# A change to a kernel

A Trainium2 kernel in Tile. Each change is traced through the code before it is run; then its result is given, and at the end why.

## The inputs

From the reference program:

~~~python
D_MODEL = 1024
BATCH = 1
SEQ = 1024
DEPTH = 1
CHUNK = 64
EPS = 1e-6
N_BRANCH = 2
CONV_DIM = D_MODEL
CONV_WIDTH = 3
SSM_EXPAND = 2
D_SSM = SSM_EXPAND * D_MODEL
SSM_HEAD_DIM = 64
SSM_HEADS = D_SSM // SSM_HEAD_DIM
SSM_GROUPS = 8
SSM_STATE = 128
SSM_CONV_WIDTH = 4
SSM_CONV_DIM = D_SSM + 2 * SSM_GROUPS * SSM_STATE
DT_MIN = 1e-3
DT_MAX = 1e-1
D_FF = 4 * D_MODEL
N_MOD = 6
kernel_name = "hybrid_shortconv_ssd_gated_trunk"
_drawn_inputs = setup_inputs
def setup_inputs(seed: int = 0) -> dict:
    key = jax.random.key(seed)
    ks = jax.random.split(key, 24)
    d_proj = sum(proj_sizes())
    f32 = jnp.float32
    def nrm(k, shape, scale):
        return jax.random.normal(k, shape, f32) * scale
    dt0 = jnp.exp(jax.random.uniform(ks[10], (DEPTH, SSM_HEADS), f32,
                                     np.log(DT_MIN), np.log(DT_MAX)))
    dt_bias = dt0 + jnp.log(-jnp.expm1(-dt0))
    return {
        "x": nrm(ks[0], (BATCH, SEQ, D_MODEL), 1.0),
        "c": nrm(ks[1], (BATCH, D_MODEL), 1.0),
        "w_ada": nrm(ks[2], (DEPTH, D_MODEL, N_MOD * D_MODEL), 0.5 * D_MODEL ** -0.5),
        "b_ada": nrm(ks[3], (DEPTH, N_MOD * D_MODEL), 0.02),
        "ln1": 1.0 + nrm(ks[4], (DEPTH, D_MODEL), 0.1),
        "ln2": 1.0 + nrm(ks[5], (DEPTH, D_MODEL), 0.1),
        "w_in": nrm(ks[6], (DEPTH, D_MODEL, d_proj), D_MODEL ** -0.5),
        "conv_w": nrm(ks[7], (DEPTH, CONV_WIDTH, CONV_DIM), CONV_WIDTH ** -0.5),
        "ssm_conv_w": nrm(ks[8], (DEPTH, SSM_CONV_WIDTH, SSM_CONV_DIM), SSM_CONV_WIDTH ** -0.5),
        "ssm_conv_b": nrm(ks[9], (DEPTH, SSM_CONV_DIM), 0.01),
        "dt_bias": dt_bias,
        "a_log": jnp.log(jax.random.uniform(ks[11], (DEPTH, SSM_HEADS), f32, 1.0, 16.0)),
        "d_skip": 1.0 + nrm(ks[12], (DEPTH, SSM_HEADS), 0.1),
        "ssm_norm_w": 1.0 + nrm(ks[13], (DEPTH, D_SSM), 0.1),
        "w_conv_out": nrm(ks[14], (DEPTH, CONV_DIM, D_MODEL), CONV_DIM ** -0.5),
        "w_ssm_out": nrm(ks[15], (DEPTH, D_SSM, D_MODEL), D_SSM ** -0.5),
        "w_o": nrm(ks[16], (DEPTH, D_MODEL, D_MODEL), D_MODEL ** -0.5),
        "w_up": nrm(ks[17], (DEPTH, D_MODEL, D_FF), D_MODEL ** -0.5),
        "w_down": nrm(ks[18], (DEPTH, D_FF, D_MODEL), D_FF ** -0.5),
        "final_norm": 1.0 + nrm(ks[19], (D_MODEL,), 0.1),
    }
def setup_inputs(seed=0):
    import zlib
    import numpy as np
    out = dict(_drawn_inputs(seed))
    spreads = {}
    factors = {'ssm_conv_b': 8.0, 'd_skip': 7.332, 'ssm_norm_w': 3.407}
    for name, (base, spread) in spreads.items():
        noise = np.random.default_rng([zlib.crc32(name.encode()), seed]).standard_normal(out[name].shape)
        drawn = base * np.exp(spread * noise) if base else spread * noise
        out[name] = __import__('jax').numpy.asarray(drawn.astype(out[name].dtype))
    for name, factor in factors.items():
        out[name] = (out[name] * factor).astype(out[name].dtype)
    return out
~~~

## The kernel

This version passes the check below. Parts that the changes do not touch are left out, as marked.

~~~python
import contextlib
import concourse.bass as bass
import concourse.tile as tile
from concourse import mybir
from concourse.masks import make_identity, make_upper_triangular
F32 = mybir.dt.float32
F32R = mybir.dt.float32r
I32 = mybir.dt.int32
AF = mybir.ActivationFunctionType
ALU = mybir.AluOpType
PSUM = bass.MemoryType.PSUM
DRAM = bass.MemoryType.DRAM
P = 128
T = 1024
H = 512
KT = 8
NH = 32
NG = 8
NC_ = 8
EPS = 1e-6
RSQRT_SEED = 0x5F3759DF
NYE = 4
PARTS = ((0, 512, (1, 4, 6)), (512, 256, (1, 3, 4, 6)), (768, 256, (2, 5)))
LN1, LN2, FNORM = 0, 8, 16
CONVW = 24
SCW = CONVW + 24
SCB = SCW + 128
SNW = SCB + 32
BADA = SNW + 16
DSK = BADA + 48
NPAR = DSK + 16
def hybrid_trunk(tc, xT, par, hrows, crow, wada1, wada2, win, wdt, wco, wso, wo, wup, wdt_, wdn, out):
    nc = tc.nc
    pe, act, dve, pool, sp = nc.tensor, nc.scalar, nc.vector, nc.gpsimd, nc.sync
    def tt(o, a, b, op, eng=dve):
        return eng.tensor_tensor(out=o, in0=a, in1=b, op=op)
    def stt(o, a, s, b, op0, op1):
        return dve.scalar_tensor_tensor(out=o, in0=a, scalar=s, in1=b, op0=op0, op1=op1)
    def tsc(o, a, s1, s2, op0, op1, eng=dve):
        return eng.tensor_scalar(out=o, in0=a, scalar1=s1, scalar2=s2, op0=op0, op1=op1)
    hs = [slice(0, H), slice(H, T)]
    cp = tc.alloc_tile_pool(name="const", bufs=1)
    wp = tc.alloc_tile_pool(name="weights", bufs=4)
    dp = tc.alloc_tile_pool(name="scratch", bufs=1, space=DRAM)
    cp2 = tc.alloc_tile_pool(name="const2", bufs=1, side="right")
    mm = tc.alloc_tile_pool(name="mm", bufs=4, space=PSUM)
    prm = cp.tile([P, NPAR], F32, name="prm")
    ident = cp.tile([P, P], F32, name="ident")
    tri = cp.tile([P, P], F32, name="tri")
    ones = cp.tile([P, P], F32, name="ones")
    onec = cp.tile([P, P], F32R, name="onec")
    mcol = cp.tile([P, 48], F32, name="mcol")
    s1c = cp.tile([P, 8], F32, name="s1c")
    s2c = cp.tile([P, 8], F32, name="s2c")
    g1c = cp.tile([P, 8], F32, name="g1c")
    cp.tile([P, 24], F32, name="lpad")
    dcs = cp2.tile([P, 64], F32, name="dc")
    rp = tc.alloc_tile_pool(name="rpad", bufs=1, side="right")
    rp.tile([P, 24], F32, name="rpad")
    gl_d = dp.tile([16, P, T], F32, name="gl_d")
    y_d = dp.tile([16, P, T], F32, name="y_d")
    at_d = dp.tile([8, P, T], F32, name="at_d")
    s_d = dp.tile([8, P, T], F32, name="s_d")
    ac_d = dp.tile([NH, T], F32, name="ac_d")
    ssq_d = dp.tile([NG, T], F32, name="ssq_d")
    rst_d = dp.tile([NG, T], F32, name="rst_d")
    x1_d = dp.tile([8, P, T], F32, name="x1_d")
    hid_d = dp.tile([8, P, T], F32, name="hid_d")
    op_d = dp.tile([3, 4, P, 7, H], F32, name="op_d")
    z_d = dp.tile([16, P, T], F32, name="z_d")
    yc_d = dp.tile([8, P, T], F32, name="yc_d")
    def load_raw(src):
        raw = wp.tile([P, T], F32, name="wraw", bufs=3)
        sp.dma_start(raw, src)
        return raw
    def load_w(src, raw=None, eng=dve):
        if raw is None:
            raw = load_raw(src)
        hi = wp.tile([P, T], F32R, name="whi")
        act.copy(hi, raw)
        lo = wp.tile([P, T], F32R, name="wlo")
        tt(lo, raw, hi.bitcast(F32), ALU.subtract, eng=eng)
        return hi, lo
    def split(hi, lo, src):
        act.copy(hi, src)
        tt(lo, src, hi.bitcast(F32), ALU.subtract)
    def shift_split(hi, lo, src, col):
        act.activation(hi, src, AF.Identity, bias=col)
        return stt(lo, src, col, hi.bitcast(F32), ALU.add, ALU.subtract)
    last_mm = [None]
    def mm3(outs, wh, wl, xh, xl, start, stop):
        for o, h_, l_ in zip(outs, xh, xl):
            pe.matmul(o, lhsT=wh, rhs=h_, start=start, stop=False)
            pe.matmul(o, lhsT=wh, rhs=l_, start=False, stop=False)
        for o, h_ in zip(outs, xh):
            last_mm[0] = pe.matmul(o, lhsT=wl, rhs=h_, start=False, stop=stop)
    def proj(w, xh, xl, nk=KT, base=0, halves=(0, 1), width=H):
        wh, wl = w
        ps = [mm.tile([P, H], F32, name="mm")[:, :width] for _ in halves]
        for k in range(nk):
            c0 = base + k * P
            mm3(ps, wh[:, c0:c0 + P], wl[:, c0:c0 + P], [xh[k][h] for h in halves], [xl[k][h] for h in halves],
                k == 0, k == nk - 1)
        return ps
    def gtile(g):
        return 40 + 6 * g
    def tops_of(x4, c2, dc):
        t11, t12, t21, t22 = x4
        tt(t11, t12, t11, ALU.subtract)
        stt(t12, t22, dc, t12, ALU.add, ALU.subtract)
        stt(t22, t22, c2, t11, ALU.add, ALU.subtract)
        stt(t21, t21, c2, t22, ALU.add, ALU.subtract)
        return t11, t22, t12, t21
    def strassen_pair(tp_, w0, w1, X, evac, keep=True):
        a, b, c, d = [mm.tile([P, H], F32, name="mm") for _ in range(4)]
        r0, r1 = load_raw(w0), load_raw(w1)
        k1, k2 = hs
        def prod(o, w, i, x, first, last):
            for k in range(4):
                s_ = slice(i * H + k * P, i * H + k * P + P)
                for j, (l_, r_) in enumerate(((w[0], x[k][0]), (w[0], x[k][1]), (w[1], x[k][0]))):
                    last_mm[0] = pe.matmul(o, lhsT=l_[:, s_], rhs=r_, start=first and k == j == 0,
                                           stop=k == 3 and j == 2, skip_group_check=True)
        def wsplit(src, n=T):
            hi = wp.tile([P, T], F32R, name="whi")[:, :n]
            act.copy(hi, src)
            lo = wp.tile([P, T], F32R, name="wlo")[:, :n]
            tt(lo, src, hi.bitcast(F32), ALU.subtract)
            return hi, lo
        wa = wsplit(r0)
        s12 = tp_.tile([P, T], F32, name="s12", bufs=1)
        s34 = tp_.tile([P, T], F32, name="s34", bufs=1)
        tt(s12[:, k1], r1[:, k1], r1[:, k2], ALU.add)
        tt(s12[:, k2], s12[:, k1], r0[:, k1], ALU.subtract)
        w12 = wsplit(s12)
        tt(s34[:, k1], r0[:, k1], r1[:, k1], ALU.subtract)
        tt(s34[:, k2], r0[:, k2], s12[:, k2], ALU.subtract)
        w34 = wsplit(s34)
        wb = wsplit(r1[:, k2], H)
        cu, cq = [tp_.tile([P, H], F32, name=n) for n in ("cu", "cq")]
        prod(a, wa, 0, X["11"], True, False)
        act.copy(cu, a)
        prod(b, w12, 1, X["T2"], True, True)
        tt(cu, b, cu, ALU.add)
        prod(c, w12, 0, X["T1"], True, False)
        tt(cq, c, cu, ALU.add)
        prod(d, w34, 0, X["T3"], True, False)
        tt(cq, d, cq, ALU.add)
        evac(1, 1, cq)
        prod(a, wa, 1, X["21"], False, True)
        evac(0, 0, a)
        prod(c, w34, 1, X["22"], False, True)
        cy = tp_.tile([P, H], F32, name="cy") if keep else cq
        tt(cy, c, cu, ALU.add)
        evac(0, 1, cy)
        prod(d, wb, 0, X["T4"], False, True)
        tt(cu, d, cu, ALU.add)
        evac(1, 0, cu)
    def rsqrt_eps(tp, src, scale, shape, tag):
        if shape[1] <= 8:
            n = shape[1]
            a = tp.tile([P, 32], F32, name=tag)
            m, r, t = a[:, 0:n], a[:, n:2 * n], a[:, 2 * n:3 * n]
        else:
            m, r, t = [tp.tile(shape, F32, name=tag + i) for i in "mrt"]
        tsc(m, src, scale, EPS, ALU.mult, ALU.add)
        ri = r.bitcast(I32)
        tsc(ri, m.bitcast(I32), -0.5, RSQRT_SEED, ALU.mult, ALU.add)
        for _ in range(3):
            tt(t, r, r, ALU.mult)
            stt(t, t, -0.5, m, ALU.mult, ALU.mult)
            stt(r, t, 1.5, r, ALU.add, ALU.mult)
        return r
    class Stats:
        def __init__(self, tp, pp, eng, nsum, tag=0, width=H):
            self.tp, self.pp, self.eng, self.nsum, self.tag, self.w = tp, pp, eng, nsum, tag, width
            self.n = 0
        def cols(self, sq, first, last):
            if first:
                self.st = self.pp.tile([P, H], F32, name="st")
            for j in range(self.w // P):
                pe.matmul(self.st[:, j:j + 1], lhsT=sq[:, j * P:j * P + P], rhs=ones[:, 0:1],
                          start=first and j == 0, stop=last, skip_group_check=True)
        def add(self, src):
            n, self.n = self.n, self.n + 1
            acc = self.nsum and n == 0
            s_ = self.tp.tile([P, H], F32, name="sacc" if acc else f"ssq{self.tag}", bufs=2)[:, :self.w]
            act.activation(s_, src, AF.Square)
            if acc:
                self.acc = s_
            elif n < self.nsum:
                self.last_add = tt(self.acc, self.acc, s_, ALU.add, eng=self.eng)
                if n == self.nsum - 1:
                    self.cols(self.acc, True, n == 7)
            else:
                self.cols(s_, n == 0, n == 7)
            if n == 7:
                st = self.st
                nb = self.w // P
                r = rsqrt_eps(self.tp, st[:, 0:nb], 1.0 / T, [P, nb], "nst")
                dg = self.tp.tile([P, 4, P], F32, name="sdg", bufs=1)[:, 0:nb, :]
                self.dg = tt(dg, ident.unsqueeze(1).broadcast_to([P, nb, P]), r.unsqueeze(2).broadcast_to([P, nb, P]), ALU.mult)
                self.rb = self.pp.tile([P, H], F32, name="st")[:, :self.w]
                pe.matmul(self.rb, lhsT=ones, rhs=dg.rearrange("p j t -> p (j t)"), start=True, stop=True)
    d0 = tc.alloc_tile_pool(name="dtc", bufs=1, side="right")
    dt_t = d0.tile([P, NC_, NH], F32, name="dt_t")
    de_t = d0.tile([P, NC_, NH], F32, name="de_t")
    acum = d0.tile([P, NC_, NH], F32, name="acum")
    edec = d0.tile([P, NC_, NH], F32, name="edec")
    hw = d0.tile([P, 128], F32, name="hw")
    hb = d0.tile([P, 64], F32, name="hb")[:, 0:32]
    z2 = d0.tile([P, NC_ * NH], F32, name="z2")
    up = tc.alloc_tile_pool(name="u", bufs=1, side="right")
    uh = [[up.tile([P, H], F32R, name=f"uh{k}{h}") for h in (0, 1)] for k in range(KT)]
    ul = [[up.tile([P, H], F32R, name=f"ul{k}{h}") for h in (0, 1)] for k in range(KT)]
    cbp = tc.alloc_tile_pool(name="cbp", bufs=1)
    glp = tc.alloc_tile_pool(name="glp", bufs=2)
    xk = {k: tc.alloc_tile_pool(name=f"xk{k}", bufs=1) for k in (3, 2, 1, 0)}
    p0x = tc.alloc_tile_pool(name="p0x", bufs=1)
    p0 = tc.alloc_tile_pool(name="p0", bufs=2)
    ps0 = tc.alloc_tile_pool(name="ps0", bufs=2, space=PSUM)
    cb = cbp.tile([P, T], F32, name="cb")
    ct = glp.tile([P, T], F32, name="ct", tag="glt")
    dve.memset(ones, 1.0)
    dve.tensor_copy(onec, ones)
    make_identity(nc, ident)
    make_upper_triangular(nc, tri, val=1.0, diag=True)
    crw = glp.tile([1, T], F32, name="crw", tag="glt")
    sp.dma_start(crw, crow)
    sp.dma_start(prm, par)
    for h in (0, 1):
        ps = mm.tile([P, H], F32, name="mm")
        pe.matmul(ps, lhsT=ones[0:1, :], rhs=crw[:, hs[h]], start=True, stop=True)
        act.activation(ct[:, hs[h]], ps, AF.Tanh, scale=0.5)
        stt(cb[:, hs[h]], ct[:, hs[h]], 1.0, ps, ALU.add, ALU.mult)
    xt = [[xk[k % 4].tile([P, H], F32, name=f"x{k}{h}") for h in (0, 1)] for k in range(KT)]
    wa = {}
    def load_ada(j):
        for q in (1, 0):
            wa[j, q] = p0.tile([P, T], F32, name="wada", bufs=8)
            sp.dma_start(wa[j, q], wada1[j, :, q])
    for h in (0, 1):
        for k in range(KT):
            sp.dma_start(xt[k][h], xT[k, :, hs[h]])
        if h == 0:
            load_ada(0)
    raws = [load_raw(win[f]) for f in (0, 1)]
    load_ada(1)
    raws.append(load_raw(win[2]))
    raws.append(p0.tile([P, T], F32, name='wx', bufs=1))
    sp.dma_start(raws[3], win[3])
    wps = mm.tile([P, H], F32, name="mm")
    def gemv(w_, o):
        return dve.tensor_tensor_reduce(out=w_, in0=w_, in1=cb, scale=0.5, scalar=prm[:, BADA + o:BADA + o + 1],
                                        op0=ALU.mult, op1=ALU.add, accum_out=mcol[:, o:o + 1])
    def warm(n, x_):
        for _ in range(n):
            pe.matmul(wps, lhsT=ones, rhs=x_, start=True, stop=True)
    warm(4, xt[0][0])
    st = ps0.tile([P, H], F32, name="st")
    for h in (0, 1):
        acc = None
        for k in range(KT):
            sq = p0.tile([P, H], F32, name="ssq" if k else "sacc", bufs=4 if k else 2)
            act.activation(sq, xt[k][h], AF.Square)
            if k:
                tt(acc, acc, sq, ALU.add)
            else:
                acc = sq
        for j in range(4):
            pe.matmul(st[:, 4 * h + j:4 * h + j + 1], lhsT=acc[:, j * P:j * P + P], rhs=ones[:, 0:1],
                      start=h == j == 0, stop=True, skip_group_check=True)
    warm(2, acc)
    r = rsqrt_eps(p0, st[:, 0:8], 1.0 / T, [P, 8], "nst")
    rbs = []
    for h in (0, 1):
        dg = p0.tile([P, 4, P], F32, name="sdg", bufs=1)
        rdy = tt(dg, ident.unsqueeze(1).broadcast_to([P, 4, P]),
                 r[:, 4 * h:4 * h + 4].unsqueeze(2).broadcast_to([P, 4, P]), ALU.mult)
        ps = ps0.tile([P, H], F32, name="st")
        pe.matmul(ps, lhsT=ones, rhs=dg.rearrange("p j t -> p (j t)"), start=True, stop=True)
        rb = p0x.tile([P, H], F32, name=f"rb{h}")
        rbc = act.copy(rb, ps)
        rbs.append(rb)
    ws = []
    sps = [[None, None] for _ in range(4)]
    for h in (0, 1):
        for f in range(4):
            pl, nm = (mm, "mm") if f < 2 else (ps0, ("sx", "st")[h])
            sps[f][h] = pl.tile([P, H], F32, name=nm)
    for j in range(KT):
        if j > 1:
            load_ada(j)
        if j in (0, 1):
            with tc.issue_after(rdy.ins), (tc.issue_after(rbc.ins) if j else contextlib.nullcontext()):
                for f in range(2):
                    ws.append(load_w(win[2 * j + f], raws[2 * j + f]))
        with tc.issue_after(rdy.ins) if j else contextlib.nullcontext():
            gemv(wa[j, 1], 8 + j)
            gemv(wa[j, 0], j)
        stt(s1c[:, j:j + 1], mcol[:, 8 + j:9 + j], 1.0, prm[:, LN1 + j:LN1 + j + 1], ALU.add, ALU.mult)
        for h in (0, 1):
            x_ = xt[j][h]
            stt(x_, x_, s1c[:, j:j + 1], rbs[h], ALU.mult, ALU.mult)
            rdy = shift_split(uh[j][h], ul[j][h], x_, mcol[:, j:j + 1])
        if j == 0:
            continue
        for jj in ((0, 1) if j == 1 else (j,)):
            for h in (0, 1):
                for f in range(4):
                    mm3([sps[f][h]], ws[f][0][:, jj * P:jj * P + P], ws[f][1][:, jj * P:jj * P + P],
                        [uh[jj][h]], [ul[jj][h]], jj == 0, jj == KT - 1)
    def gl_evac(f, ps):
        t = glp.tile([P, T], F32, name="glt")
        for h in (0, 1):
            act.activation(t[:, hs[h]], ps[h], AF.Tanh, scale=0.5)
        act.dma_start(gl_d[f], t)
    for f in range(4):
        gl_evac(f, sps[f])
    p0.release()
    p0x.release()
    ws = [load_w(win[f]) for f in (4, 5)]
    tks, X = [], {n: [] for n in ("11", "21", "22", "T1", "T2", "T3", "T4")}
    dc1 = dcs[:, 8:12]
    tt(dc1, mcol[:, 4:8], mcol[:, 0:4], ALU.subtract)
    for k in range(4):
        tks.append(tc.alloc_tile_pool(name=f"tk{k}", bufs=1, side="right", reuse_waits="tile"))
        with tc.issue_after(rdy.ins):
            ts4 = tops_of(xt[k] + xt[k + 4], mcol[:, 4 + k:5 + k], dc1[:, k:k + 1])
        for i, t in enumerate(ts4):
            o = [tks[-1].tile([P, H], F32R, name=f"t{i}{j}") for j in (0, 1)]
            split(*o, t)
            X[f"T{i + 1}"].append(o)
        X["11"].append([uh[k][0], ul[k][0]])
        X["21"].append([uh[k + 4][0], ul[k + 4][0]])
        X["22"].append([uh[k + 4][1], ul[k + 4][1]])
        xk[k].release()
    for f in (4, 5):
        gl_evac(f, proj(ws[f - 4], uh, ul))
    p0d = tc.alloc_tile_pool(name="p0d", bufs=1, reuse_waits="tile")
    wdr = p0d.tile([P, KT, NH], F32, name="wdr")
    sp.dma_start(wdr, wdt)
    wd = p0d.tile([P, KT, 2 * NH], F32R, name="wd")
    act.copy(wd[:, :, 0:NH], wdr)
    tt(wd[:, :, NH:2 * NH], wdr, wd[:, :, 0:NH].bitcast(F32), ALU.subtract)
    dtT = p0d.tile([2 * NH, T], F32, name="dtT", tag="dact")
    for h in (0, 1):
        ps = ps0.tile([P, H], F32, name="st")
        for k in range(KT):
            pe.matmul(ps[:2 * NH], lhsT=wd[:, k, :], rhs=uh[k][h], start=k == 0, stop=False)
            pe.matmul(ps[:2 * NH], lhsT=wd[:, k, :], rhs=ul[k][h], start=False, stop=k == KT - 1)
        act.copy(dtT[:, hs[h]], ps[:2 * NH])
    sel = p0d.tile([2 * NH, NH], F32, name="sel")
    tt(sel, ident[:2 * NH, 0:NH], ident[:2 * NH, NH:2 * NH], ALU.add)
    ps = ps0.tile([P, H], F32, name="st")
    for c in range(NC_):
        pe.matmul(ps[:, c * NH:c * NH + NH], lhsT=dtT[:, c * P:c * P + P], rhs=sel, start=True, stop=True)
    C2 = NC_ * NH
    act.copy(z2, ps[:, :C2])
    p0d.release()
    ps0.release()
    pe1 = tc.alloc_tile_pool(name="pe1", bufs=2, reuse_waits="tile")
    gem = iter(range(32))
    def gemvs(n):
        for _, i in zip(range(n), gem):
            w_ = pe1.tile([P, T + 32], F32, name="wv", bufs=1)[:, 0:T]
            pool.dma_start(w_, wada2[i])
            gemv(w_, 16 + i)
    def as3(a):
        return a.rearrange("p (c h) -> p c h", c=NC_)
    def dt_chain():
        dc_ = pe1.tile([P, T + 32], F32, name="wv", bufs=1)
        v, ev, den = [dc_[:, C2 * i:C2 * i + C2] for i in range(3)]
        dtb, alg = dc_[:, 3 * C2:3 * C2 + NH], dc_[:, 3 * C2 + NH:3 * C2 + 2 * NH]
        sp.dma_start(dtb, hrows[0].partition_broadcast(P))
        sp.dma_start(alg, hrows[1].partition_broadcast(P))
        tt(as3(v), as3(z2), dtb.unsqueeze(1).broadcast_to([P, NC_, NH]), ALU.add)
        act.activation(ev, v, AF.Abs)
        act.activation(ev, ev, AF.Exp, scale=-1.0)
        tsc(den, ev, 2.0, None, ALU.add, ALU.bypass)
        dve.reciprocal(den, den)
        tt(ev, ev, den, ALU.mult)
        tt(z2, ev, ev, ALU.mult)
        tsc(den, z2, 2.0 / 19.0, 2.0 / 17.0, ALU.mult, ALU.add)
        for n in (15, 13, 11, 9, 7, 5, 3, 1):
            tt(den, den, z2, ALU.mult)
            tsc(den, den, 2.0 / n, None, ALU.add, ALU.bypass)
        tt(den, den, ev, ALU.mult)
        dtf = dt_t.rearrange("p c h -> p (c h)")
        stt(dtf, v, 0.0, den, ALU.max, ALU.add)
        act.activation(alg, alg, AF.Exp)
        stt(as3(z2), dt_t, -1.0, alg.unsqueeze(1).broadcast_to([P, NC_, NH]), ALU.mult, ALU.mult)
        tsc(hw, prm[:, SCW:SCW + 128], 0.5, None, ALU.mult, ALU.bypass)
        tsc(hb, prm[:, SCB:SCB + 32], 0.5, None, ALU.mult, ALU.bypass)
    for f in range(6, 16, 2):
        ts_ = [glp.tile([P, T], F32, name="glt") for _ in (0, 1)]
        def gl_ev(i, h, src):
            act.activation(ts_[i][:, hs[h]], src, AF.Tanh, scale=0.5)
        if f == 8:
            dt_chain()
        elif f > 8:
            gemvs(3)
        strassen_pair(pe1, win[f], win[f + 1], X, gl_ev)
        for i in (0, 1):
            act.dma_start(gl_d[f + i], ts_[i])
    for g in range(NG):
        ts_ = [glp.tile([P, T], F32, name="glt") for _ in (0, 1)]
        def z_ev(i, h, src):
            t = ts_[i][:, hs[h]]
            act.activation(t, src, AF.Tanh, scale=0.5)
            stt(t, t, 1.0, src, ALU.add, ALU.mult)
        gemvs(3)
        strassen_pair(pe1, win[gtile(g) + 4], win[gtile(g) + 5], X, z_ev)
        for i in (0, 1):
            act.dma_start(z_d[2 * g + i], ts_[i])
    stt(s2c, mcol[:, 32:40], 1.0, prm[:, LN2:LN2 + 8], ALU.add, ALU.mult)
    tsc(g1c, mcol[:, 16:24], 0.5, None, ALU.mult, ALU.bypass)
    def taps(o, v, f):
        w0 = CONVW + 3 * f
        act.mul(o, v[:, 2:2 + T], prm[:, w0 + 2:w0 + 3])
        for j in (1, 0):
            stt(o, v[:, j:j + T], prm[:, w0 + j:w0 + j + 1], o, ALU.mult, ALU.add)
    for f0 in range(0, NYE, 2):
        ys_ = []
        for f in (f0, f0 + 1):
            y = glp.tile([P, T], F32, name="glt")
            v = pe1.tile([P, T + 32], F32, name="wv", bufs=1)
            pool.memset(v[:, 0:2], 0.0)
            keep = {}
            def v_ev(i, h, src):
                if (i, h) == (1, 1):
                    keep[0] = src
                elif (i, h) == (0, 0):
                    act.copy(y[:, hs[0]], src)
                else:
                    tt(v[:, 2 + H * h:2 + H * h + H], src, keep[0] if h else y[:, hs[0]], ALU.mult)
            strassen_pair(pe1, win[17 + 3 * f], win[16 + 3 * f], X, v_ev)
            taps(y, v, f)
            ys_.append(y)
        def y_ev(i, h, src):
            tt(ys_[i][:, hs[h]], src, ys_[i][:, hs[h]], ALU.mult)
        strassen_pair(pe1, win[18 + 3 * f0], win[21 + 3 * f0], X, y_ev)
        for i in (0, 1):
            act.dma_start(yc_d[f0 + i], ys_[i])
# ... lines 445 to 447 left out
    p0e = tc.alloc_tile_pool(name="p0e", bufs=1, reuse_waits="tile")
    ps1 = tc.alloc_tile_pool(name="ps1", bufs=2, space=PSUM)
    with tc.issue_after(last_mm[0].ins):
        strict = p0e.tile([P, P], F32, name="strict")
        tsc(strict, tri, -1.0, 1.0, ALU.mult, ALU.add)
        ps = ps1.tile([P, H], F32, name="st")
        pe.matmul(ps[:, :C2], lhsT=tri, rhs=z2, start=True, stop=True)
        act.copy(acum.rearrange("p c h -> p (c h)"), ps[:, :C2])
        ps = ps1.tile([P, H], F32, name="st")
        pe.matmul(ps[:, :C2], lhsT=strict, rhs=z2, start=True, stop=True)
        pe.matmul(ps[:, C2:2 * C2], lhsT=ones, rhs=z2, start=True, stop=True)
        v = p0e.tile([P, C2], F32, name="v")
        act.activation(v, ps[:, :C2], AF.Exp)
        act.activation(edec.rearrange("p c h -> p (c h)"), ps[:, C2:2 * C2], AF.Exp)
        tt(de_t.rearrange("p c h -> p (c h)"), dt_t.rearrange("p c h -> p (c h)"), v, ALU.mult)
        acT = p0e.tile([NH, T], F32, name="acT", tag="dact")
        for h in (0, 1):
            ps = ps1.tile([P, H], F32, name="st")
            for c in range(4):
                pe.transpose(ps[:NH, c * P:c * P + P], acum[:, 4 * h + c, :], ident)
            act.copy(acT[:, hs[h]], ps[:NH])
        act.dma_start(ac_d, acT)
    p0e.release()
    ps1.release()
    glp.release()
    cbp.release()
    p2g = [tc.alloc_tile_pool(name=f"p2g{i}", bufs=1, reuse_waits="tile") for i in (0, 1)]
    p2 = tc.alloc_tile_pool(name="p2", bufs=2, reuse_waits="tile")
    p2t = tc.alloc_tile_pool(name="p2t", bufs=2, reuse_waits="tile")
    pcf = tc.alloc_tile_pool(name="pcf", bufs=2, reuse_waits="tile")
    psA = tc.alloc_tile_pool(name="psA", bufs=2, space=PSUM)
    psB = tc.alloc_tile_pool(name="psB", bufs=1, space=PSUM)
    psC = tc.alloc_tile_pool(name="psC", bufs=1, space=PSUM)
    def xbc_tile(win_i, ci, dst):
        ps = proj(load_w(win[win_i]), uh, ul)
        raw = p2t.tile([P, T + 3], F32, name="raw")
        pool.memset(raw[:, 0:3], 0.0)
        for h in (0, 1):
            act.copy(raw[:, 3 + H * h:3 + H * h + H], ps[h])
        a = p2t.tile([P, T], F32, name="cacc")
        for h in (0, 1):
            act.activation(a[:, hs[h]], ps[h], AF.Identity, bias=hb[:, ci:ci + 1], scale=hw[:, 4 * ci + 3:4 * ci + 4])
        for j in (2, 1, 0):
            stt(a, raw[:, j:j + T], hw[:, 4 * ci + j:4 * ci + j + 1], a, ALU.mult, ALU.add)
        act.activation(dst, a, AF.Tanh)
        stt(dst, dst, 1.0, a, ALU.add, ALU.mult)
    def proj_group(g):
        pg = p2g[g % 2]
        xs = pg.tile([P, 2, T], F32, name="xs")
        bf = pg.tile([P, T], F32, name="bf")
        cf = pg.tile([P, T], F32, name="cf")
        b = gtile(g)
        xbc_tile(b + 0, 2 * g, xs[:, 0, :])
        xbc_tile(b + 1, 2 * g + 1, xs[:, 1, :])
        xbc_tile(b + 2, 16 + g, bf)
        xbc_tile(b + 3, 24 + g, cf)
        return xs, bf, cf
    def ssd_group(g, xs, bf, cf, prev):
        state = None
        for c in range(NC_):
            cs = slice(c * P, c * P + P)
            acb = p2.tile([P, 4, P], F32, name="acb")
            sp.dma_start(acb, ac_d[4 * g:4 * g + 4, cs].partition_broadcast(P))
            A = psA.tile([P, 512], F32, name="A")
            pe.matmul(A[:, 0:P], lhsT=bf[:, cs], rhs=cf[:, cs], start=True, stop=True)
            pe.transpose(A[:, 128:256], xs[:, 0, cs], ident)
            pe.transpose(A[:, 256:384], xs[:, 1, cs], ident)
            pe.transpose(A[:, 384:512], bf[:, cs], ident)
            smk = p2.tile([P, P], F32, name="smk")
            tt(smk, A[:, 0:P], tri, ALU.mult)
            xd = p2.tile([P, 4, 64], F32, name="xd")
            xq = A[:, 128:384].rearrange("p (r k) -> p r k", r=4)
            tt(xd, xq, dt_t[:, c, 4 * g:4 * g + 4].unsqueeze(2).broadcast_to([P, 4, 64]), ALU.mult)
            if c < NC_ - 1:
                bt = p2.tile([P, P], F32, name="bt")
                act.copy(bt, A[:, 384:512])
                xe = p2.tile([P, 4, 64], F32, name="xe")
                tt(xe, xq, de_t[:, c, 4 * g:4 * g + 4].unsqueeze(2).broadcast_to([P, 4, 64]), ALU.mult)
            seg = p2.tile([P, 4, P], F32, name="seg")
# ... lines 527 to 531 left out
            Bk = psB.tile([P, 512], F32, name="B")
# ... lines 533 to 537 left out
            if c > 0:
# ... lines 539 to 542 left out
                ebc = p2.tile([P, 2, P], F32, name="ebc")
                for q in (0, 1):
                    act.activation(ebc[64 * q:64 * q + 64], acb[64 * q:64 * q + 64, q::2, :], AF.Exp)
                t1 = p2.tile([P, 2, P], F32, name="t1")
# ... lines 547 to 554 left out
            if c < NC_ - 1:
                C = psC.tile([P, H], F32, name="C")[:, 0:256]
                last = pe.matmul(C, lhsT=bt, rhs=xe.rearrange("p r k -> p (r k)"), start=True, stop=True)
                ns = p2.tile([P, 4, 64], F32, name="state")
# ... lines 559 to 567 left out
            if c == 5:
                zs = [p2.tile([P, T], F32, name="zs") for _ in (0, 1)]
# ... lines 570 to 578 left out
    def finish(prev, last):
# ... lines 580 to 583 left out
        for h in (0, 1):
            sqh, sql = [p2.tile([P, H], F32R, name=n, bufs=1) for n in ("sqh", "sql")]
            split(sqh, sql, zs[0][:, hs[h]])
            row = p2.tile([1, H], F32, name="row", bufs=1)
            ps = psC.tile([P, H], F32, name="C")
# ... lines 589 to 593 left out
    def rstd(i):
        sq = p2.tile([32, P], F32, name="sq", bufs=1)
        sp.dma_start(sq, ssq_d[4 * i:4 * i + 4].rearrange("g (c t) -> (g c) t", t=P))
        r = rsqrt_eps(p2, sq, 1.0 / 1024.0, [32, P], "y")
        tsc(r, r, 0.5, None, ALU.mult, ALU.bypass)
        act.dma_start(rst_d[4 * i:4 * i + 4].rearrange("g (c t) -> (g c) t", t=P), r)
    def conv_tile(f):
        ccs = pcf.tile([P, T], F32, name="ccs")
        v = pcf.tile([P, T + 2], F32, name="vv")
# ... lines 603 to 614 left out
    def drive(gen):
        try:
            next(gen)
            return None
        except StopIteration as e:
            return e.value
# ... lines 621 to 631 left out
    yy = tc.alloc_tile_pool(name="yy", bufs=8, side="right", reuse_waits="tile")
    yc = []
    for f in range(8):
        ccs = pcf.tile([P, T], F32, name="ccs")
        sp.dma_start(ccs, yc_d[f])
        y = yy.tile([P, 2, T], F32R, name="ys")
# ... lines 638 to 642 left out
    gp = tc.alloc_tile_pool(name="gp", bufs=3, side="right", reuse_waits="tile")
    gen = ssd_group(NG - 1, *cur, prev)
    prev = None
    for f in range(8):
        drive(gen)
        gt = gp.tile([P, T], F32, name="gt")
        sp.dma_start(gt, gl_d[f])
        ps = proj(load_w(wco[f]), ych, ycl)
# ... lines 651 to 654 left out
    p4 = tc.alloc_tile_pool(name="p4", bufs=2, side="right", reuse_waits="tile")
# ... lines 656 to 658 left out
    for b in range(4):
        yh, yl = [], []
        for k in range(4):
            kk = 4 * b + k
            if k % 2 == 0:
                rb_ = p4.tile([P, T], F32, name="rb", bufs=1)
                sp.dma_start(rb_, rst_d[kk // 2].partition_broadcast(P))
            yr = p4.tile([P, T], F32, name="yr")
            sp.dma_start(yr, y_d[kk])
            stt(yr, yr, prm[:, SNW + kk:SNW + kk + 1], rb_, ALU.mult, ALU.mult)
            ys = yy.tile([P, 2, T], F32R, name="ys")
# ... lines 670 to 672 left out
        if b == 1:
            for p_ in (psC, psB, psA, p2, p2g[1], p2g[0]):
                p_.release()
            sl = tc.alloc_tile_pool(name="slots", bufs=17, reuse_waits="tile")
            p5 = tc.alloc_tile_pool(name="p5", bufs=2, side="right", reuse_waits="tile")
        for f in range(8):
            if f % 2 == 0:
                w = load_w(wso[b, f // 2])
            if b == 0:
# ... lines 682 to 685 left out
                gt = gp.tile([P, T], F32, name="gt")
# ... lines 687 to 691 left out
            if b > 1:
                gt = gp.tile([P, T], F32, name="gt")
                sp.dma_start(gt, gl_d[8 + f])
            if b == 2:
                pc = p5.tile([P, T], F32, name="pc")
                sp.dma_start(pc, at_d[f])
            ps = proj(w, yh, yl, nk=4, base=(f % 2) * 512)
            for h in (0, 1):
                if b == 1:
                    at[f][h] = sl.tile([P, H], F32, name=f"s{h}")
# ... lines 702 to 708 left out
                if b == 3:
# ... lines 710 to 712 left out
                    mh[f][h] = sl.tile([P, H], F32R, name=f"s{h}")
                    ml[f][h] = sl.tile([P, H], F32R, name=f"s{h}")
# ... lines 715 to 720 left out
    xp = tc.alloc_tile_pool(name="x1", bufs=1, side="right", reuse_waits="tile")
    p6 = tc.alloc_tile_pool(name="p6", bufs=2, side="right", reuse_waits="tile")
    tp = tc.alloc_tile_pool(name="tops", bufs=1, reuse_waits="tile")
    pst = tc.alloc_tile_pool(name="pst", bufs=2, space=PSUM)
    x1 = [[None, None] for _ in range(8)]
    u2 = [[None, None] for _ in range(8)]
    for h in (0, 1):
        st = Stats(p6, pst, pool, 7)
        for f in range(8):
            x_ = xp.tile([P, H], F32, name=f"x{f}{h}")
# ... lines 731 to 736 left out
        for k in range(8):
            x_ = x1[k][h]
            stt(x_, x_, s2c[:, k:k + 1], st.rb, ALU.mult, ALU.mult)
            u2[k][h] = [sl.tile([P, H], F32R, name=f"s{h}") for _ in (0, 1)]
            shift_split(*u2[k][h], x_, mcol[:, 24 + k:25 + k])
    u2h, u2l = [[[u2[k][h][i] for h in (0, 1)] for k in range(8)] for i in (0, 1)]
    ws = [load_w(wup[24 + i]) for i in range(4)]
    for h in (0, 1):
        for i in range(4):
            ps, = proj(ws[i], u2h, u2l, halves=(h,))
            r = p6.tile([P, H], F32, name="hid0", bufs=3)
# ... lines 748 to 750 left out
    X = {n: [] for n in ("11", "21", "22", "T1", "T2", "T3", "T4")}
    tt(dcs[:, 0:4], mcol[:, 28:32], mcol[:, 24:28], ALU.subtract)
    for k in range(4):
        for i, t in enumerate(tops_of(x1[k] + x1[k + 4], mcol[:, 28 + k:29 + k], dcs[:, k:k + 1])):
            o = [(sl.tile([P, H], F32R, name="s1") if i == 3 else tp.tile([P, H], F32R, name=f"t{i}{k}{j}")) for j in (0, 1)]
# ... lines 756 to 762 left out
    ph = tc.alloc_tile_pool(name="hids", bufs=3, side="right", reuse_waits="tile")
    pe_ = tc.alloc_tile_pool(name="up", bufs=2, side="right", reuse_waits="tile")
    def stage(src):
        hr = ph.tile([P, 2, H], F32, name="hr")
        pool.dma_start(hr, src)
        return hr
    def stage_hid(i):
        return stage(hid_d[i].rearrange("p (h t) -> p h t", h=2))
    ups = [(8 * s + k, 8 * s + k + 4, s, k) for s in range(3) for k in range(4)] + [(28, 29, 3, 4), (30, 31, 3, 6)]
    for i0, i1, s, k in ups:
        hp = pe_.tile([P, 7, H], F32, name="hp")
        def up_evac(i, h, src):
            r = hp[:, 2 * i + h, :]
            act.activation(r, src, AF.Relu)
            act.activation(r, r, AF.Square)
# ... lines 778 to 794 left out
    op = tc.alloc_tile_pool(name="ops", bufs=5, reuse_waits="tile")
    xp = tc.alloc_tile_pool(name="x2", bufs=1, reuse_waits="tile")
    ds = tc.alloc_tile_pool(name="ds", bufs=4, side="right", reuse_waits="tile")
    x1 = [[xp.tile([P, H], F32, name=f"y{f}{h}") for h in (0, 1)] for f in range(8)]
    cus = [xp.tile([P, H], F32, name=f"c{p}") for p in range(4)]
    def operand(srcs):
        t = op.tile([P, 2, 4, H], F32R, name="op")
        for q, s_ in enumerate(srcs):
            split(t[:, 0, 2 * q:2 * q + 2, :], t[:, 1, 2 * q:2 * q + 2, :], s_())
        return t
    def hid_block(b):
        hh, hl = [], []
        for j in (0, 1):
            t = operand([lambda i=4 * b + 2 * j + q: hrs.pop(0) if hrs else stage_hid(i) for q in (0, 1)])
            for q in (0, 1):
                hh.append([t[:, 0, 2 * q + h, :] for h in (0, 1)])
                hl.append([t[:, 1, 2 * q + h, :] for h in (0, 1)])
        return hh, hl
    def gate(f, h, src):
        stt(x1[f][h], src, mcol[:, 40 + f:41 + f], x1[f][h], ALU.mult, ALU.add)
# ... lines 815 to 820 left out
        ps = proj(w, hh, hl, nk=4, base=(f % 2) * 512)
        for h in (0, 1):
            gate(f, h, ps[h])
    def raw_of(s, parts):
        r = ds.tile([P, 2, H], F32, name="dr")
        for i, (f, k) in enumerate(parts):
            sp.dma_start(r[:, i, :], wdt_[s, f, :, hs[k]])
        return [r[:, i, :] for i in range(len(parts))]
    for s in range(3):
        bank, s12 = [None] * 4, [None] * 4
        def piece(n, p):
# ... lines 832 to 836 left out
            if n == 2:
                a21, a22 = raw_of(s, [(f1, 0), (f1, 1)])
                a11, = raw_of(s, [(f0, 0)])
                s12[p] = ds.tile([P, 2, H], F32, name="s12")
# ... lines 841 to 845 left out
            v = ds.tile([P, H], F32, name="s34", bufs=3)
# ... lines 847 to 853 left out
        for n, blk in enumerate((0, 2, 5, 4, 3, 1, 6)):
            t = operand([lambda q=q: stage(op_d[s, 2 * q:2 * q + 2, :, blk, :].rearrange("k p t -> p k t")) for q in (0, 1)])
            first = n in (0, 2, 3, 5)
            for q in (0, 1):
                wh = wp.tile([P, T], F32R, name="whi")
                wl = wp.tile([P, T], F32R, name="wlo")
# ... lines 860 to 867 left out
                for i in (0, 1):
                    p = 2 * q + i
                    if first:
                        bank[p] = mm.tile([P, H], F32, name="mm")
# ... lines 872 to 887 left out
    p7 = tc.alloc_tile_pool(name="p7", bufs=2, side="right", reuse_waits="tile")
    hh, hl = hid_block(1)
    ws = [load_w(wdn[1, i]) for i in range(4)]
    for t0, tw, onpool in PARTS:
        h, o = t0 // H, t0 % H
        win_ = slice(o, o + tw)
        st = Stats(p7, pst, pool, 6, width=tw)
# ... lines 895 to 902 left out
        rbs_ = p7.tile([P, H], F32, name="ut")[:, :tw]
# ... lines 904 to 912 left out
def kernel(**inputs):
# ... lines 914 to 917 left out
    D = 1024
    def cols(v):
        v = np.asarray(v)
        return v.reshape(-1, P).T
    def tiles(w, kt=KT):
        k, f = w.shape
        return np.ascontiguousarray(w.reshape(k // P, P, f // P, P).transpose(2, 1, 0, 3)).reshape(f // P, P, k)
    def kblocks(w):
        k, f = w.shape
        r = w.reshape(k // 512, 4, P, f // 256, 2, P)
        return np.ascontiguousarray(r.transpose(0, 3, 2, 4, 1, 5)).reshape(k // 512, f // 256, P, 1024)
    x = a["x"][0]
    wada = a["w_ada"][0]
# ... lines 931 to 956 left out
        "win": tiles(np.concatenate(order, axis=1)),
# ... lines 958 to 967 left out
    aps = [nc.dram_tensor(k, v.shape, mybir.dt.from_np(v.dtype), kind="ExternalInput").ap() for k, v in arrays.items()]
    out = nc.dram_tensor("out_T", (8, P, T), F32, kind="ExternalOutput").ap()
# ... lines 970 to 975 left out
~~~

## The check

Each version is built for the chip and then run in the instruction-level simulator with its race detector on. The run must end, and the outputs must be finite and agree with the reference within bounds. A version can fail by a data race, a semaphore race, a deadlock, NaN or inf, wrong values, a read of memory that it has not written, or a refusal by the build. The simulator fills memory that was never written with NaN and refuses most reads of bytes that still belong to an earlier tile. Tile gives a tile its slot at its first write; tiles of one tag take their slots in the order in which the code first writes them, while other ready work may be reordered; a deadlock over slots is found when the kernel is built.

## Change 1, to the kernel above

~~~diff
--- before.py
+++ after.py
@@ -226,100 +226,199 @@
     make_identity(nc, ident)
     make_upper_triangular(nc, tri, val=1.0, diag=True)
     crw = glp.tile([1, T], F32, name="crw", tag="glt")
+    block = nc.cur_bb.bb.instructions
+    head = len(block)
     sp.dma_start(crw, crow)
     sp.dma_start(prm, par)
     for h in (0, 1):
         ps = mm.tile([P, H], F32, name="mm")
         pe.matmul(ps, lhsT=ones[0:1, :], rhs=crw[:, hs[h]], start=True, stop=True)
-        act.activation(ct[:, hs[h]], ps, AF.Tanh, scale=0.5)
-        stt(cb[:, hs[h]], ct[:, hs[h]], 1.0, ps, ALU.add, ALU.mult)
+        rows_c = (ps,) if h == 0 else (rows_c[0], ps)
+    wps = mm.tile([P, H], F32, name="mm")
+    def warm(n):
+        for _ in range(n):
+            pe.matmul(wps[:, 0:P], lhsT=ones, rhs=ones, start=True, stop=True)
     xt = [[xk[k % 4].tile([P, H], F32, name=f"x{k}{h}") for h in (0, 1)] for k in range(KT)]
     wa = {}
+    def load_x(h):
+        for k in range(KT):
+            sp.dma_start(xt[k][h], xT[k, :, hs[h]])
     def load_ada(j):
         for q in (1, 0):
-            wa[j, q] = p0.tile([P, T], F32, name="wada", bufs=8)
+            wa[j, q] = p0.tile([P, T], F32, name="wada", bufs=4)
             sp.dma_start(wa[j, q], wada1[j, :, q])
-    for h in (0, 1):
-        for k in range(KT):
-            sp.dma_start(xt[k][h], xT[k, :, hs[h]])
-        if h == 0:
-            load_ada(0)
-    raws = [load_raw(win[f]) for f in (0, 1)]
-    load_ada(1)
-    raws.append(load_raw(win[2]))
-    raws.append(p0.tile([P, T], F32, name='wx', bufs=1))
-    sp.dma_start(raws[3], win[3])
-    wps = mm.tile([P, H], F32, name="mm")
+    whs, wls, raws = [], [], []
+    def load_f(f):
+        raws.append(load_raw(win[f]))
+        pl, nh, nl, n = (wp, "whi", "wlo", None) if f < 4 else (p0, "whx", "wlx", 4)
+        whs.append(pl.tile([P, T], F32R, name=nh, bufs=n))
+        wls.append(pl.tile([P, T], F32R, name=nl, bufs=n))
+    def halves_of(f):
+        act.copy(whs[f], raws[f])
+        act.mul(wls[f], raws[f], -1.0)
+        pool.dma_start(wls[f], win[f], accum_op=ALU.add)
     def gemv(w_, o):
         return dve.tensor_tensor_reduce(out=w_, in0=w_, in1=cb, scale=0.5, scalar=prm[:, BADA + o:BADA + o + 1],
                                         op0=ALU.mult, op1=ALU.add, accum_out=mcol[:, o:o + 1])
-    def warm(n, x_):
-        for _ in range(n):
-            pe.matmul(wps, lhsT=ones, rhs=x_, start=True, stop=True)
-    warm(4, xt[0][0])
+    load_x(0)
+    load_ada(0)
+    for f in range(3):
+        load_f(f)
+    load_ada(1)
+    for f in range(3, 6):
+        load_f(f)
+    load_ada(2)
+    accs = {}
+    def square(h, k):
+        sq = p0.tile([P, H], F32, name="ssq" if k else "sacc", bufs=2 if k else 1)
+        act.activation(sq, xt[k][h], AF.Square)
+        if k:
+            tt(accs[h], accs[h], sq, ALU.add)
+        else:
+            accs[h] = sq
     st = ps0.tile([P, H], F32, name="st")
-    for h in (0, 1):
-        acc = None
-        for k in range(KT):
-            sq = p0.tile([P, H], F32, name="ssq" if k else "sacc", bufs=4 if k else 2)
-            act.activation(sq, xt[k][h], AF.Square)
-            if k:
-                tt(acc, acc, sq, ALU.add)
-            else:
-                acc = sq
+    def sums(h):
         for j in range(4):
-            pe.matmul(st[:, 4 * h + j:4 * h + j + 1], lhsT=acc[:, j * P:j * P + P], rhs=ones[:, 0:1],
+            pe.matmul(st[:, 4 * h + j:4 * h + j + 1], lhsT=accs[h][:, j * P:j * P + P], rhs=ones[:, 0:1],
                       start=h == j == 0, stop=True, skip_group_check=True)
-    warm(2, acc)
-    r = rsqrt_eps(p0, st[:, 0:8], 1.0 / T, [P, 8], "nst")
-    rbs = []
-    for h in (0, 1):
-        dg = p0.tile([P, 4, P], F32, name="sdg", bufs=1)
-        rdy = tt(dg, ident.unsqueeze(1).broadcast_to([P, 4, P]),
-                 r[:, 4 * h:4 * h + 4].unsqueeze(2).broadcast_to([P, 4, P]), ALU.mult)
+    def root(h):
+        r = rsqrt_eps(p0, st[:, 4 * h:4 * h + 4], 1.0 / T, [P, 4], "nst")
+        dg = p0.tile([P, 4, P], F32, name="sdg", tag="ssq", bufs=2)
+        tt(dg, ident.unsqueeze(1).broadcast_to([P, 4, P]), r.unsqueeze(2).broadcast_to([P, 4, P]), ALU.mult)
+        return dg
+    def spread(dg):
         ps = ps0.tile([P, H], F32, name="st")
         pe.matmul(ps, lhsT=ones, rhs=dg.rearrange("p j t -> p (j t)"), start=True, stop=True)
-        rb = p0x.tile([P, H], F32, name=f"rb{h}")
-        rbc = act.copy(rb, ps)
+        return ps
+    def keep_rb(ps):
+        rb = p0x.tile([P, H], F32, name=f"rb{len(rbs)}")
+        act.copy(rb, ps)
         rbs.append(rb)
-    ws = []
-    sps = [[None, None] for _ in range(4)]
+    def scale_col(j):
+        gemv(wa[j, 1], 8 + j)
+        stt(s1c[:, j:j + 1], mcol[:, 8 + j:9 + j], 1.0, prm[:, LN1 + j:LN1 + j + 1], ALU.add, ALU.mult)
+    def scaled(j, h, rb=None):
+        x_ = xt[j][h]
+        stt(x_, x_, s1c[:, j:j + 1], rbs[h] if rb is None else rb, ALU.mult, ALU.mult)
+    def shift_hi(j, h):
+        act.activation(uh[j][h], xt[j][h], AF.Identity, bias=mcol[:, j:j + 1])
+    def shift_lo(j, h):
+        return stt(ul[j][h], xt[j][h], mcol[:, j:j + 1], uh[j][h].bitcast(F32), ALU.add, ALU.subtract)
+    sps = {}
+    def part(js, fs, h, kinds=(0, 1, 2)):
+        for f in fs:
+            if (f, h) not in sps:
+                pl, nm = (mm, "mm") if (f < 4) == (h == 0) else (ps0, "sx" if f % 4 < 2 else "st")
+                sps[f, h] = pl.tile([P, H], F32, name=nm)
+        for j in js:
+            for f in fs:
+                for i in kinds:
+                    w_, v_ = ((whs, uh), (whs, ul), (wls, uh))[i]
+                    pe.matmul(sps[f, h], lhsT=w_[f][:, j * P:j * P + P], rhs=v_[j][h], start=j == i == 0,
+                              stop=j == KT - 1 and i == 2, skip_group_check=True)
+    def gl_half(f, h):
+        t = glp.tile([P, T], F32, name="glt")
+        for i in (0, 1):
+            act.activation(t[:, hs[i]], sps[f + i, h], AF.Tanh, scale=0.5)
+            act.dma_start(gl_d[f + i][:, hs[h]], t[:, hs[i]])
+    rbs = []
+    warm(16)
+    for k in range(KT):
+        square(0, k)
     for h in (0, 1):
-        for f in range(4):
-            pl, nm = (mm, "mm") if f < 2 else (ps0, ("sx", "st")[h])
-            sps[f][h] = pl.tile([P, H], F32, name=nm)
+        act.activation(ct[:, hs[h]], rows_c[h], AF.Tanh, scale=0.5)
+        stt(cb[:, hs[h]], ct[:, hs[h]], 1.0, rows_c[h], ALU.add, ALU.mult)
+    sums(0)
+    warm(8)
+    halves_of(0)
+    dg = root(0)
+    ps = spread(dg)
+    halves_of(1)
+    warm(10)
+    scale_col(0)
+    scaled(0, 0, ps)
+    keep_rb(ps)
+    gemv(wa[0, 0], 0)
+    shift_hi(0, 0)
+    halves_of(2)
+    halves_of(3)
+    for j in range(1, KT):
+        scale_col(j)
+        shift_lo(j - 1, 0)
+        if j == 1:
+            for i in (0, 1):
+                part((0,), range(4), 0, (i,))
+        scaled(j, 0)
+        gemv(wa[j, 0], j)
+        shift_hi(j, 0)
+        if j == 1:
+            load_ada(3)
+            load_x(1)
+            halves_of(4)
+        if j == 2:
+            load_ada(4)
+            load_f(6)
+            load_f(7)
+            part((1,), range(4), 0, (0, 1))
+            part((0, 1), range(4), 0, (2,))
+            halves_of(5)
+        if j == 3:
+            load_ada(5)
+            part((2,), range(4), 0)
+            part((0, 1, 2), (4, 5), 0, (0, 1))
+            square(1, 0)
+            square(1, 1)
+            halves_of(6)
+        if j == 4:
+            load_ada(6)
+            part((3,), range(4), 0)
+            part((3,), (4, 5), 0, (0, 1))
+            part((0, 1, 2, 3), (4, 5), 0, (2,))
+            for k in (2, 3, 4):
+                square(1, k)
+            halves_of(7)
+            part((0, 1, 2, 3), (6,), 0, (0, 1))
+        if j == 5:
+            load_ada(7)
+            part((4,), range(6), 0)
+            part((4,), (6,), 0, (0, 1))
+            for k in (5, 6, 7):
+                square(1, k)
+            part((0, 1, 2, 3, 4), (6,), 0, (2,))
+            sums(1)
+        if j == 6:
+            part((5,), range(7), 0)
+            dg = root(1)
+        if j == 7:
+            keep_rb(spread(dg))
+            part((6,), range(7), 0)
+            part(range(7), (7,), 0)
+    shift_lo(7, 0)
+    part((7,), range(8), 0)
+    scaled(0, 1)
     for j in range(KT):
-        if j > 1:
-            load_ada(j)
-        if j in (0, 1):
-            with tc.issue_after(rdy.ins), (tc.issue_after(rbc.ins) if j else contextlib.nullcontext()):
-                for f in range(2):
-                    ws.append(load_w(win[2 * j + f], raws[2 * j + f]))
-        with tc.issue_after(rdy.ins) if j else contextlib.nullcontext():
-            gemv(wa[j, 1], 8 + j)
-            gemv(wa[j, 0], j)
-        stt(s1c[:, j:j + 1], mcol[:, 8 + j:9 + j], 1.0, prm[:, LN1 + j:LN1 + j + 1], ALU.add, ALU.mult)
-        for h in (0, 1):
-            x_ = xt[j][h]
-            stt(x_, x_, s1c[:, j:j + 1], rbs[h], ALU.mult, ALU.mult)
-            rdy = shift_split(uh[j][h], ul[j][h], x_, mcol[:, j:j + 1])
-        if j == 0:
-            continue
-        for jj in ((0, 1) if j == 1 else (j,)):
-            for h in (0, 1):
-                for f in range(4):
-                    mm3([sps[f][h]], ws[f][0][:, jj * P:jj * P + P], ws[f][1][:, jj * P:jj * P + P],
-                        [uh[jj][h]], [ul[jj][h]], jj == 0, jj == KT - 1)
-    def gl_evac(f, ps):
-        t = glp.tile([P, T], F32, name="glt")
-        for h in (0, 1):
-            act.activation(t[:, hs[h]], ps[h], AF.Tanh, scale=0.5)
-        act.dma_start(gl_d[f], t)
-    for f in range(4):
-        gl_evac(f, sps[f])
+        shift_hi(j, 1)
+        if j < KT - 1:
+            scaled(j + 1, 1)
+        rdy = shift_lo(j, 1)
+        if j < 4:
+            gl_half(2 * j, 0)
+        part((j,), range(4, 8), 1)
+    for f in (0, 2):
+        for f_ in (f, f + 1):
+            part(range(KT), (f_,), 1)
+    last_of = {}
+    pinned = {e_.engine for e_ in (pe, act, dve, sp)}
+    for i_ in block[head:]:
+        if i_.engine in pinned:
+            if i_.engine in last_of:
+                tc.add_manual_dep(i_, last_of[i_.engine].name, mybir.DependencyInfo(
+                    mybir.DependencyClass.NoSync, mybir.DependencyReason.DATA))
+            last_of[i_.engine] = i_
+    for f in (4, 6, 0, 2):
+        gl_half(f, 1)
     p0.release()
     p0x.release()
-    ws = [load_w(win[f]) for f in (4, 5)]
     tks, X = [], {n: [] for n in ("11", "21", "22", "T1", "T2", "T3", "T4")}
     dc1 = dcs[:, 8:12]
     tt(dc1, mcol[:, 4:8], mcol[:, 0:4], ALU.subtract)
@@ -335,8 +434,6 @@
         X["21"].append([uh[k + 4][0], ul[k + 4][0]])
         X["22"].append([uh[k + 4][1], ul[k + 4][1]])
         xk[k].release()
-    for f in (4, 5):
-        gl_evac(f, proj(ws[f - 4], uh, ul))
     p0d = tc.alloc_tile_pool(name="p0d", bufs=1, reuse_waits="tile")
     wdr = p0d.tile([P, KT, NH], F32, name="wdr")
     sp.dma_start(wdr, wdt)
@@ -392,14 +489,14 @@
         stt(as3(z2), dt_t, -1.0, alg.unsqueeze(1).broadcast_to([P, NC_, NH]), ALU.mult, ALU.mult)
         tsc(hw, prm[:, SCW:SCW + 128], 0.5, None, ALU.mult, ALU.bypass)
         tsc(hb, prm[:, SCB:SCB + 32], 0.5, None, ALU.mult, ALU.bypass)
-    for f in range(6, 16, 2):
+    for f in range(8, 16, 2):
         ts_ = [glp.tile([P, T], F32, name="glt") for _ in (0, 1)]
         def gl_ev(i, h, src):
             act.activation(ts_[i][:, hs[h]], src, AF.Tanh, scale=0.5)
-        if f == 8:
+        if f == 10:
             dt_chain()
-        elif f > 8:
-            gemvs(3)
+        elif f > 10:
+            gemvs(4)
         strassen_pair(pe1, win[f], win[f + 1], X, gl_ev)
         for i in (0, 1):
             act.dma_start(gl_d[f + i], ts_[i])
~~~

### Trace

1. Hunks in diff order.
   - Head: `block`/`head` are captured and `ct`/`cb` move later. `rows_c` holds two `mm` banks, and `wps` takes a third.
   - Loads: `wada` goes from 8 to 4 buffers. Eight weight tiles go through `wraw` (3), `whi`/`wlo` (4 each) and new `whx`/`wlx` (4 each in `p0`).
   - `halves_of`: the low half becomes `act.mul` by -1 plus an accumulating DMA on the gpsimd queue.
   - Statistics: split by half; `ssq` 2, `sacc` 1, `sdg` moved to tag `ssq`.
   - `part`: order of the products, and banks in `mm`, `sx`, `st`.
   - Manual per-engine chain over `block[head:]`.
   - Tiles 4 to 7 no longer go through `proj`/`strassen_pair`; the later loop starts at 8, and `gemvs` counts change.

2. `wraw`. Tiles 0, 1, 2 fill the slots, and `load_f(3)` stands on the sync queue before `halves_of(0)` in code. Can the sync chain stall for ever? Tile 3 needs the copy and mul of tile 0. Those follow the eight squares and two tanh, which need only `load_x(0)` and `crw`, both earlier on that queue. Tile 4 needs `halves_of(1)`. Tile 5 needs `halves_of(2)`, which stands after `shift_hi(0, 0)`, needing `gemv(wa[0, 0], 0)` from `load_ada(0)`. Tiles 6 and 7 at j=2 need halves 3 and 4, already issued. No arrow runs back to a later sync load.

3. `wada`, four slots. Pairs 0 and 1 fill them. `load_ada(2)` waits for both `gemv`s of j=0, which need pair 0 only. At j=1, `load_ada(3)` follows `gemv(wa[1, 0], 1)`. At j=5, `load_ada(7)` follows the pair 5 `gemv`s. `load_x(1)` stands behind `load_ada(3)`, and its first user is `square(1, 0)` at j=3. No cycle.

4. Bank tag `mm`. First writes: rows 0, rows 1, `wps`, then `sps[0..3, 0]` at j=1. These need the rows (last read by the `cb` stt) and `wps` (last written by `warm(10)`), all earlier. Then `sps[4..7, 1]` at the first trip of the last loop: `gl_half(0, 0)` frees two banks, but f=6 needs bank `sps[2, 0]`, read only at j=1 by `gl_half(2, 0)`. Does that Scalar instruction wait for the stalled TensorE? Before it stand `shift_hi(1, 1)`, fed by `scaled(1, 1)` on Vector, and gl DMAs, none needing TensorE's new work. `sps[2, 0]` itself was completed by `part((7,), range(8), 0)`, ahead on TensorE. It proceeds.

5. Bank tag `st`, two slots. Slot 0 holds `st`, slot 1 the first `spread`. The spread ends with `scaled(0, 0, ps)` and `keep_rb(ps)`; `sps[6, 0]` takes it at j=4. `st` lives through `sums(1)` at j=5 and `root(1)` at j=6. The second spread takes it at j=7, is copied, and only then `part(range(7), (7,), 0)` first writes `sps[7, 0]`. Half 1 tiles 2 and 3 follow `gl_half(6, 0)`. Tag `sx` holds 4, 5 of half 0, then 0, 1 of half 1 after `gl_half(4, 0)`. Banks are 4+2+2 = 8.

6. Accumulation coverage. Half 0, f 0 to 3: j=0 kinds 0, 1 at trip 1; j=1 kinds 0, 1 and kind 2 of both at trip 2; then whole blocks 2 to 7. f 4, 5: 0 to 2 kinds 0, 1 at trip 3; block 3 and kind 2 of 0 to 3 at trip 4; whole after. f 6: 0 to 3, then 4, then kind 2 of 0 to 4 at trip 5; whole after. f 7: `range(7)`, then 7. Each first product is j=0, i=0, which alone starts its bank. In `st`, `sums(1)` has start false on columns 4 to 7: the earlier start cleared the whole bank's bits, so the Trainium skill's PSUM page makes these writes overwrite. Closed.

7. Values before readers. At trip j, `shift_lo(j - 1, 0)` precedes the products of block j-1, and `shift_hi(j, 0)` follows `gemv(wa[j, 0], j)`. `square(1, k)` ends at j=5, before `scaled(0, 1)`. `rbs[1]` exists from j=7. `gl_half` places tile f+i in `t[:, hs[i]]` and stores it to `gl_d[f + i][:, hs[h]]`; both halves of 0 to 7 are stored, and the loop resumes at 8.

8. `ssq`/`sacc`. The second `sacc` begins at j=3, after `sums(0)`. `dg` of `root(0)` is read by the spread before `square(1, 2)` needs its place; `dg` of `root(1)` follows the squares. `rsqrt_eps` with n=4 stays in the 32-column tile.

9. The accumulating DMA. `act.mul(wls[f], raws[f], -1.0)` writes minus the rounded weight; adding `win[f]` gives weight minus high, the old `lo`. The DMA page of the Trainium skill allows accumulate and cast only from GpSimd, which issues it here, and says an accumulate must wait for other accesses: the same tile's mul precedes it and the products follow, so Tile orders them. Does the addition happen before the rounding to float32r? The Trainium skill does not say; rounding the source first would give zero low parts. Open risk, along with a possible builder check on it.

10. Space, in bytes: const 3584, weights 45056, right constants 352, `dtc` 5888, `u` 65536, `cbp` 4096, `glp` 8192, xk 32768, `p0x` 4096 make 169568. Old `p0` is 51456, total 221024. New `p0`: 16384 + 16384 + 16384 + 2048 + 4096 + 256 = 55552, total 225120. The limit is at most 229376, and the old total already exceeds 208 KiB, so the full scratch is not taken off here. The ssd phase's printed tiles reach about 224480 with further `p2` lines left out, so 225120 probably fits.

11. `gemvs`: f=12, 14 give 8, then 8 groups of 3 give 24, exactly 32; `zip(range(n), gem)` drops none. Columns 16 to 47 are complete before `s2c` reads them.

12. The chain. Each pinned instruction gets an edge to its predecessor on the same engine in code order. Steps 2 to 5 follow that order and find no cycle. If the captured list were not live, only order would be lost, since data dependencies remain Tile's. `rdy` is the last `shift_lo`, so `tops_of` still stands behind it.

13. Weighing: slots, banks, coverage and counts close. The riskiest access is `pool.dma_start(wls[f], win[f], accum_op=ALU.add)`; its engine is the legal one and its order is closed by the preceding `act.mul` on the same tile, while its rounding order remains open. A pass is forecast, with wrong values or a build refusal over that DMA as the main alternatives.

Verdict before the run: it passes the check (chance of passing: 70 in 100).

### Result

The version passed the check.

## Why change 1 passed

A near version read memory that it had not written, or went out of bounds:

~~~text
RuntimeError: Attempt to read data for sbuf tensor whi_226 (id: 83) accessed memory that's uninitialized
~~~

From that version to this one:

~~~diff
--- before.py
+++ after.py
@@ -341,8 +341,4 @@
     gemv(wa[0, 0], 0)
     shift_hi(0, 0)
-    for f in range(4):
-        part((0,), (f,), 0, (0,))
-    for f in range(4):
-        part((0,), (f,), 0, (1,))
     halves_of(2)
     halves_of(3)
@@ -350,4 +346,7 @@
         scale_col(j)
         shift_lo(j - 1, 0)
+        if j == 1:
+            for i in (0, 1):
+                part((0,), range(4), 0, (i,))
         scaled(j, 0)
         gemv(wa[j, 0], j)
~~~

`part` reads tiles that `halves_of` and `shift_lo` fill, so its place in the code is the weak point. In Tile a reader is tied to writes already traced, and one placed ahead of the write gets no edge to it.

Here the first products, `part((0,), range(4), 0, (i,))`, stand at `j == 1`. By then `halves_of(0)` to `halves_of(3)` have written `whs[0]` to `whs[3]`, `shift_hi(0, 0)` has written `uh[0][0]`, and `shift_lo(j - 1, 0)`, just above them, has written `ul[0][0]`.

The near version put `part((0,), (f,), 0, (0,))` for four f before `halves_of(2)`. Tiles 0 and 1 were filled, but 2 and 3 were not. The message names `whi_226` as uninitialized; that is likely `whs[2]`, the first unwritten one in the loop. Its second loop, kind 1, would also have read `ul[0][0]` before `shift_lo(0, 0)`; the run stopped earlier, so that is not run. The deciding rule comes from the message and the check: memory must be written before it is read.

Later trips keep the order: `halves_of(4)` and `halves_of(5)` precede the j == 3 products, `halves_of(6)` those of j == 4, and `halves_of(7)` those of j == 7.

On a chip. No chip run of this version is shown, and a pass in the simulator leaves that open.

The trace in hindsight. Step 7 came nearest to the deciding point: it places `shift_lo(j - 1, 0)` and the shift column before their readers. It never sets `halves_of(2)` and `halves_of(3)` against the first read of `whs[2]` and `whs[3]`, which is where the near version broke; step 9 orders only the low halves, in one clause.

Recounted, 169568 + 55552 = 225120 bytes, 4+2+2 = 8 banks and 8+24 = 32 `gemv`s hold. The result settles, for build and simulator, step 10's doubt on space and step 9's on a builder check of the accumulating DMA; of the rounding order it shows only that the outputs stay within bounds. Step 10's "probably fits" compared against a phase with left-out lines, and step 12's live list was a guess about the builder.

To carry over. When a change hand-interleaves products with the preparation of their operands, list for each `part` call every weight index and block it reads, and check that the writing call for each stands earlier in the code, the high halves as well as the low.
